# A change to a kernel

A Trainium2 kernel in Tile. Each change is traced through the code before it is run; then its result is given, and at the end why.

## The inputs

From the reference program:

~~~python
D_MODEL = 1024
BATCH = 1
SEQ = 1024
DEPTH = 1
D_MIX = D_MODEL
D_FOX = D_MIX // 2
D_RET = D_MIX - D_FOX
FOX_HEADS = 8
FOX_HEAD_DIM = D_FOX // FOX_HEADS
RET_HEADS = 4
RET_HEAD_DIM = D_RET // RET_HEADS
D_FF = 2816
BLOCK_Q = 128
RET_CHUNK = 128
ROPE_BASE = 10000.0
LN_EPS = 1e-5
N_MOD = 9
DEEPNORM_ALPHA = (2.0 * DEPTH) ** 0.25
DEEPNORM_BETA = (8.0 * DEPTH) ** -0.25
FFN_RES_WEIGHT = 0.5
SPLITS = [D_FOX, 2 * D_FOX, 3 * D_FOX, 3 * D_FOX + FOX_HEADS,
          3 * D_FOX + FOX_HEADS + D_RET, 3 * D_FOX + FOX_HEADS + 2 * D_RET,
          3 * D_FOX + FOX_HEADS + 3 * D_RET]
D_IN_PROJ = 3 * D_FOX + FOX_HEADS + 4 * D_RET
kernel_name = "fox_retnet_hymba_macaron_deepnorm_adaln"
_first_inputs = setup_inputs
_narrow_inputs = setup_inputs
~~~

The reference program's inputs, by name, type and shape:

~~~text
x: float32 [1, 1024, 1024]
c: float32 [1, 1024]
w_ada: float32 [1, 1024, 9216]
b_ada: float32 [1, 9216]
ffn1_w_gate: float32 [1, 1024, 2816]
ffn1_w_up: float32 [1, 1024, 2816]
ffn1_w_down: float32 [1, 2816, 1024]
ln1_g: float32 [1, 1024]
ln1_b: float32 [1, 1024]
w_in: float32 [1, 1024, 3592]
fox_b_f: float32 [1, 8]
ret_gn_g: float32 [1, 512]
ret_gn_b: float32 [1, 512]
w_o: float32 [1, 1024, 1024]
ln2_g: float32 [1, 1024]
ln2_b: float32 [1, 1024]
ffn2_w_gate: float32 [1, 1024, 2816]
ffn2_w_up: float32 [1, 1024, 2816]
ffn2_w_down: float32 [1, 2816, 1024]
ln3_g: float32 [1, 1024]
ln3_b: float32 [1, 1024]
~~~

## The kernel

This version passes the check below.

~~~python
from contextlib import ExitStack
import numpy as np
import concourse.bass as bass
import concourse.tile as tile
from concourse import mybir
from concourse.masks import make_identity
from concourse._compat import with_exitstack
F32 = mybir.dt.float32
F32R = mybir.dt.float32r
BF16 = mybir.dt.bfloat16
AF = mybir.ActivationFunctionType
ALU = mybir.AluOpType
AX = mybir.AxisListType
P = 128
D = 1024
S = 1024
KT = D // P
TT = S // P
DFF = 2816
NF = DFF // P
FB = 3
ALPHA = 2.0 ** 0.25
EPS = 1e-5
FOX_H, FOX_D = 8, 64
RET_H, RET_D = 4, 128
C_FQ, C_FK, C_FV, C_FL = 0, 512, 1024, 1536
C_RQ, C_RK, C_RV, C_RG = 1544, 2056, 2568, 3080
NEG = -3.0e38
WARM = 70
MOD_FROM = 2
FOX_BANKS = dict(a=2, s=3, t=2, o=1)
FOX_PER = [1.6, 1.6, 1.6, 5.0, 4.0, 2.0, 4, 4]
def shape_tables():
    half = RET_D // 2
    inv = (10000.0 ** (-np.arange(half, dtype=np.float64) / half)).astype(np.float32)
    ang = (np.arange(S, dtype=np.float32)[:, None] * inv[None, :]).astype(np.float32)
    cos = np.cos(ang.astype(np.float64)).astype(np.float32).T
    sin = np.sin(ang.astype(np.float64)).astype(np.float32).T
    cosT = np.concatenate([cos, cos], axis=0)
    sinT = np.concatenate([-sin, sin], axis=0)
    lg = np.log1p(-np.power(2.0, -5.0 - np.arange(RET_H)))
    idx = np.arange(P, dtype=np.float64)
    dT = np.where(idx[None, :] >= idx[:, None], 1.0, 0.0)[:, None, :] * np.exp(-lg[None, :] * (idx[:, None] + 1.0))[:, :, None]
    qdec = np.exp(lg[None, :] * (idx[:, None] + 1.0))
    kdec = np.exp(lg[None, :] * (P - 1.0 - idx[:, None]))
    cdec = np.exp(lg * P)
    tri = np.where(idx[None, :] >= idx[:, None], 1.0, 0.0)
    tabs = {"cosT": cosT, "sinT": sinT, "dT": dT, "qdec": qdec, "kdec": kdec, "tri": tri}
    return {n: np.ascontiguousarray(a.astype(np.float32)) for n, a in tabs.items()}, [float(np.float32(v)) for v in cdec]
@with_exitstack
def layer(ctx, tc, t, out, cdec):
    nc = tc.nc
    V, A, G, T, Q = nc.vector, nc.scalar, nc.gpsimd, nc.tensor, nc.sync
    cp = ctx.enter_context(tc.tile_pool(name="cp", bufs=1))
    mp = ctx.enter_context(tc.tile_pool(name="mp", bufs=1))
    dp = ctx.enter_context(tc.tile_pool(name="dp", bufs=1, space=bass.MemoryType.DRAM))
    psum = {}
    def open_psum(stack, name, **banks):
        psum["pool"] = stack.enter_context(tc.tile_pool(name=name, bufs=1, space=bass.MemoryType.PSUM))
        psum["banks"] = banks
    def f32(x):
        return x.bitcast(F32)
    def bank(tag):
        return psum["pool"].tile([P, 512], F32, tag=tag, name="ps_" + tag, bufs=psum["banks"][tag])
    def slot(tag, bufs, shape, dtype):
        return mp.tile(shape, dtype, tag=tag, name=tag, bufs=bufs)
    def hslot():
        return slot("hT", 16, [P, 2, 512], F32R)
    def accslot(shape=(P, 1024)):
        return slot("acc", 8, list(shape), F32)
    def rawslot(shape):
        return slot("raw", 2, shape, F32)
    def wslot(shape):
        return slot("w", 6, shape, F32R)
    def rowslot(shape=(P, 1024), dtype=F32):
        return slot("row", 2, list(shape), dtype)
    def gateslot():
        return slot("gate", 2, [P, 1024], F32)
    def tmpslot(dtype=F32):
        return slot("tmp", 2, [P, 512], dtype)
    def split(h, l, src, eng=None):
        A.copy(h, src)
        (eng or V).tensor_tensor(l, src, f32(h), ALU.subtract)
    open_psum(ctx, "psum", a=2, s=3, t=2, o=1)
    crow = slot("tmp", 2, [8, P], F32)
    Q.dma_start(crow, t["c"].rearrange("o (k p) -> (o k) p", p=P))
    rows = slot("tmp", 2, [72, P], F32)
    Q.dma_start(rows, t["b_ada"].rearrange("o (k p) -> (o k) p", p=P))
    ident = cp.tile([P, P], F32, name="ident")
    make_identity(nc, ident)
    ident_b = cp.tile([P, P], BF16, name="ident_b")
    V.tensor_copy(ident_b, ident)
    cmask = cp.tile([P, P], BF16, name="cmask")
    G.memset(cmask, 0.0)
    G.affine_select(out=cmask, in_=cmask, compare_op=ALU.is_ge, fill=NEG, base=0,
                    pattern=[[-1, P]], channel_multiplier=1)
    ones = cp.tile([P, P], F32, name="ones")
    V.memset(ones, 1.0)
    ones_r = cp.tile([P, P], F32R, name="ones_r")
    V.tensor_copy(ones_r, ones)
    neghalf = cp.tile([P, 8], F32, name="neghalf")
    V.memset(neghalf, -0.5)
    pt = bank("o")
    T.transpose(pt[:, :8], crow, ident[:8, :8])
    cact = cp.tile([P, 8], F32, name="cact")
    A.activation(cact, pt[:, :8], AF.Silu)
    cols = cp.tile([P, 72], F32, name="cols")
    pt = bank("o")
    T.transpose(pt[:, :72], rows, ident[:72, :72])
    V.tensor_copy(cols, pt[:, :72])
    def bcol(v):
        return cols[:, 8 * v:8 * v + 8]
    ln_cols = {}
    def load_ln_cols():
        names = ("ln1_g", "ln1_b", "ln2_g", "ln2_b")
        r = slot("tmp", 2, [32, P], F32)
        for i, nm in enumerate(names):
            Q.dma_start(r[8 * i:8 * i + 8, :], t[nm].rearrange("o (k p) -> (o k) p", p=P))
        pt = bank("t")
        T.transpose(pt[:, :32], r, ident[:32, :32])
        c = cp.tile([P, 32], F32, name="ln_c")
        V.tensor_copy(c, pt[:, :32])
        ln_cols.update({n: c[:, 8 * i:8 * i + 8] for i, n in enumerate(names)})
    w_ada = t["w_ada"][0]
    mods = {}
    def mod_psum(v, wide=None):
        acc = rowslot()
        for k in range(KT):
            yield
            for h in range(1 if wide else 2):
                hs = slice(h * 512, (h + 1) * 512) if not wide else slice(0, 1024)
                raw = wide() if wide else tmpslot()
                Q.dma_start(raw, w_ada[k * P:(k + 1) * P, v * D + hs.start:v * D + hs.stop])
                if k == 0:
                    V.tensor_scalar(acc[:, hs], raw, cact[:, 0:1], None, ALU.mult)
                else:
                    V.scalar_tensor_tensor(acc[:, hs], raw, cact[:, k:k + 1], acc[:, hs], ALU.mult, ALU.add)
        yield
        ah, al = wslot([P, 1024]), wslot([P, 1024])
        split(ah, al, acc)
        yield
        pms = []
        for h in range(2):
            hs = slice(h * 512, (h + 1) * 512)
            pm = bank("a")
            T.matmul(pm, ones_r, ah[:, hs], start=True, stop=False)
            T.matmul(pm, ones_r, al[:, hs], start=False, stop=True)
            pms.append(pm)
        return pms
    def mod_row(v, scale, key, wide=None):
        pms = yield from mod_psum(v, wide)
        br = rowslot()
        Q.dma_start(br, t["b_ada"][0, v * D:(v + 1) * D].partition_broadcast(P))
        gb = gateslot()
        for h, pm in enumerate(pms):
            hs = slice(h * 512, (h + 1) * 512)
            V.tensor_tensor(gb[:, hs], pm, br[:, hs], ALU.add)
        if scale != 1.0:
            A.mul(gb, gb, scale)
        mods[key] = gb
    def mod_kept(v, scale, dst):
        pms = yield from mod_psum(v)
        br = rowslot()
        Q.dma_start(br[0:1, :], t["b_ada"][:, v * D:(v + 1) * D])
        for h, pm in enumerate(pms):
            hs = slice(h * 512, (h + 1) * 512)
            V.tensor_tensor(br[0:1, hs], pm[0:1, :], br[0:1, hs], ALU.add)
        V.tensor_scalar(br[0:1, :], br[0:1, :], scale, None, ALU.mult)
        Q.dma_start(dst, br[0:1, :])
    def mod_affine(vsh, vsc, gname, bname, key):
        r16 = cp.tile([16, P], F32, tag="r16", name="r16", bufs=1)
        for i, v in enumerate((vsc, vsh)):
            pms = yield from mod_psum(v)
            row = rowslot()
            for h, pm in enumerate(pms):
                A.copy(row[0:1, h * 512:(h + 1) * 512], pm[0:1, :])
            Q.dma_start(r16[8 * i:8 * i + 8, :], row[0:1, :].rearrange("o (k p) -> o k p", p=P))
        pt = bank("o")
        T.transpose(pt[:, :16], r16, ident[:16, :16])
        sc = cp.tile([P, 8], F32, name=f"sc{vsc}")
        a = cp.tile([P, 8], F32, name=f"a{vsc}")
        b = cp.tile([P, 8], F32, name=f"b{vsc}")
        V.scalar_tensor_tensor(sc, pt[:, 0:8], 1.0, bcol(vsc), ALU.add, ALU.add)
        V.tensor_tensor(b, pt[:, 8:16], bcol(vsh), ALU.add)
        V.tensor_tensor(a, ln_cols[gname], sc, ALU.mult)
        V.tensor_tensor(sc, ln_cols[bname], sc, ALU.mult)
        V.tensor_tensor(b, b, sc, ALU.add)
        mods[key] = (a, b)
    def mod_stream(*gens):
        for g in gens:
            yield from g
    def step(stream, n, until=None):
        for _ in range(n):
            if next(stream, stream) is stream or until in mods:
                break
    late = [None] * 3
    def to_hT(src_blocks, a_col, b_col, dst, on_v=False):
        pt = bank("t")
        for i, blk in enumerate(src_blocks):
            late[2] = T.transpose(pt[:, i * P:(i + 1) * P], blk, ident).ins
        h = tmpslot()
        A.activation(dst[:, 0, :], pt, AF.Identity, bias=b_col, scale=a_col)
        if on_v:
            V.tensor_scalar(h, pt, a_col, b_col, ALU.mult, ALU.add)
        else:
            A.activation(h, pt, AF.Identity, bias=b_col, scale=a_col)
        return V.tensor_tensor(dst[:, 1, :], h, f32(dst[:, 0, :]), ALU.subtract)
    def load_w(srcs, nk=KT, k0=0, eng=None):
        n = sum(s.shape[1] for s in srcs)
        raw = rawslot([P, nk, n])
        c = 0
        for s in srcs:
            w = s.shape[1]
            Q.dma_start(raw[:, :, c:c + w], s[k0 * P:(k0 + nk) * P, :].rearrange("(k p) c -> p k c", p=P))
            c += w
        wh, wl = wslot([P, nk, n]), wslot([P, nk, n])
        split(wh, wl, raw, eng)
        return wh, wl
    def proj_mm(pb, w, hk, k):
        wh, wl = w
        T.matmul(pb, wh[:, k, :], hk[:, 0, :], start=k == 0, stop=False)
        T.matmul(pb, wh[:, k, :], hk[:, 1, :], start=False, stop=False)
        T.matmul(pb, wl[:, k, :], hk[:, 0, :], start=False, stop=k == KT - 1)
    def proj_T(hT, w, hf):
        pb = bank("a")
        for k in range(KT):
            proj_mm(pb, w, hT[k][hf], k)
        return pb
    def steps_T(hT, w, hf):
        pb = bank("a")
        for k in range(KT):
            proj_mm(pb, w, hT[k][hf], k)
            yield
        return pb
    def steps_rows(hT, ws, tt, n):
        hf, c0 = tt // 4, (tt % 4) * P
        pv = bank("a")
        for k in range(KT):
            wh, wl = (w[:, k % 4, :] for w in ws[k // 4])
            hh = hT[k][hf][:, 0, c0:c0 + P]
            hl = hT[k][hf][:, 1, c0:c0 + P]
            T.matmul(pv[:, :n], hh, wh, start=k == 0, stop=False)
            T.matmul(pv[:, :n], hh, wl, start=False, stop=False)
            T.matmul(pv[:, :n], hl, wh, start=False, stop=k == KT - 1)
            yield
        return pv
    def run(gen):
        while True:
            try:
                next(gen)
            except StopIteration as e:
                return e.value
    def row_bcast(name, scale):
        r = rowslot()
        Q.dma_start(r, t[name][0].partition_broadcast(P))
        if scale != 1.0:
            A.mul(r, r, scale)
        return r
    def stats(x):
        st = cp.tile([P, 2, 6], F32, tag="st", name="st", bufs=4)
        for h in range(2):
            V.bn_stats(st[:, h, :], x[:, h * 512:(h + 1) * 512])
        mv = cp.tile([P, 2], F32, tag="mv", name="mv", bufs=4)
        V.bn_aggr(mv, st)
        ve = cp.tile([P, 1], F32, tag="ve", name="ve", bufs=4)
        V.tensor_scalar_add(ve, mv[:, 1:2], EPS)
        rs = cp.tile([P, 1], F32, tag="rs", name="rs", bufs=4)
        late[1] = G.tensor_tensor(rs, ve, neghalf[:, 0:1], ALU.pow).ins
        return mv, rs
    def norm(x):
        mv, rs = stats(x)
        V.tensor_scalar(x, x, mv[:, 0:1], rs, ALU.subtract, ALU.mult)
    def affine_rows(x, gr, br):
        G.tensor_tensor(x, x, gr, ALU.mult)
        G.tensor_tensor(x, x, br, ALU.add)
    def new_hT():
        return [[None, None] for _ in range(KT)]
    def block_to_hT(acc, hf, k, a, b, hT):
        hT[k][hf] = hslot()
        to_hT([acc[4 * hf + i][:, k * P:(k + 1) * P] for i in range(4)], a[:, k:k + 1], b[:, k:k + 1], hT[k][hf], k % 2 == 1)
    def half_to_hT(acc, hf, a, b, hT):
        for k in range(KT):
            block_to_hT(acc, hf, k, a, b, hT)
    BLOCKS = [[3 * i, 3 * i + 1, 3 * i + 2] for i in range(6)] + [[18, 19, 20, 21]]
    def ffn(hT, wg, wu, wd, gate, acc, finish, fp, first={}, after=None):
        def load_down(j):
            raw = rawslot([P, 1024])
            Q.dma_start(raw, wd[j * P:(j + 1) * P, :])
            G.tensor_tensor(raw, raw, mods[gate], ALU.mult)
            wh = fp.tile([P, 1024], F32R, tag="wd", name="wd", bufs=8)
            wl = fp.tile([P, 1024], F32R, tag="wd", name="wd", bufs=8)
            split(wh, wl, raw)
            return wh, wl
        for bi, blk in enumerate(BLOCKS):
            fs, wds = [], []
            for j in blk:
                pre = first.get(j, [None, None])
                w = [load_w([m[:, j * P:(j + 1) * P]]) if p is None else None for m, p in zip((wg, wu), pre)]
                if after is not None:
                    after(j, 0)
                fj = []
                for hf in range(2):
                    if hf == 1 and bi == 0 and j == blk[-1]:
                        if after is not None:
                            after(j, 1)
                        wds = [load_down(i) for i in blk]
                    pg, pu = (p[hf] if p is not None else proj_T(hT, m, hf) for m, p in zip(w, pre))
                    s = fp.tile([P, 512], F32, tag="s", name="s", bufs=2)
                    A.activation(s, pg, AF.Silu)
                    V.tensor_tensor(s, s, pu, ALU.mult)
                    if after is not None:
                        after(j, 2)
                    ft = fp.tile([P, 2, 512], F32R, tag="f", name="f", bufs=8)
                    split(ft[:, 0, :], ft[:, 1, :], s)
                    fj.append(ft)
                fs.append(fj)
                if bi > 0:
                    wds.append(load_down(j))
            last_block = bi == len(BLOCKS) - 1
            for tt in range(TT):
                if after is not None:
                    after(blk[-1], 3)
                hf, c0 = tt // 4, (tt % 4) * P
                pb = [bank("s"), bank("t")]
                for i in range(len(blk)):
                    fh = fs[i][hf][:, 0, c0:c0 + P]
                    fl = fs[i][hf][:, 1, c0:c0 + P]
                    wh, wl = wds[i]
                    st, sp = i == 0, i == len(blk) - 1
                    for dh in range(2):
                        dsl = slice(dh * 512, (dh + 1) * 512)
                        T.matmul(pb[dh], fh, wh[:, dsl], start=st, stop=False)
                        T.matmul(pb[dh], fh, wl[:, dsl], start=False, stop=False)
                    for dh in range(2):
                        dsl = slice(dh * 512, (dh + 1) * 512)
                        T.matmul(pb[dh], fl, wh[:, dsl], start=False, stop=sp)
                for dh in range(2):
                    dsl = slice(dh * 512, (dh + 1) * 512)
                    late[0] = V.tensor_tensor(acc[tt][:, dsl], pb[dh], acc[tt][:, dsl], ALU.add).ins
                if last_block:
                    finish(tt)
    a1 = cp.tile([P, 8], F32, name="a1")
    b1 = cp.tile([P, 8], F32, name="b1")
    x = t["x"][0]
    hT1, hT2, hT3 = new_hT(), new_hT(), new_hT()
    acc = [accslot() for _ in range(TT)]
    res = dp.tile([TT, P, 1024], F32, name="res")
    g3row = dp.tile([1, 1024], F32, name="g3row")
    w_in = t["w_in"][0]
    with ExitStack() as ph:
        fp = ph.enter_context(tc.tile_pool(name="ffn1", bufs=1))
        wg, wu, wd = t["ffn1_w_gate"][0], t["ffn1_w_up"][0], t["ffn1_w_down"][0]
        pgu = {0: [[bank("a"), bank("a")], [bank("s"), bank("s")]], 1: [[bank("s"), bank("o")], None]}
        for _ in range(WARM):
            T.matmul(pgu[1][0][1][:, :P], ident_b, ident_b, start=True, stop=True)
        for j in range(KT):
            js = slice(j * P, (j + 1) * P)
            xr = fp.tile([P, 8, P], F32, tag="f", name="xr", bufs=8)
            Q.dma_start(xr, x[:, js].rearrange("(t p) c -> p t c", p=P))
            pm = bank("t")
            for i, (v, dst, extra) in enumerate(((0, b1, 0.0), (1, a1, 1.0))):
                wa = fp.tile([P, 8, P], F32, tag="wd" if v == 1 or j % 2 else "f", name="wa", bufs=8)
                last_dma = Q.dma_start(wa, w_ada[:, v * D + j * P:v * D + (j + 1) * P].rearrange("(k p) c -> p k c", p=P))
                if v == 0:
                    G.tensor_tensor(wa, wa, cact.unsqueeze(2).broadcast_to([P, 8, P]), ALU.mult)
                    G.tensor_tensor(wa[:, 0:4, :], wa[:, 0:4, :], wa[:, 4:8, :], ALU.add)
                    V.tensor_tensor(wa[:, 0:2, :], wa[:, 0:2, :], wa[:, 2:4, :], ALU.add)
                    ac = wa[:, 0, :]
                    V.tensor_tensor(ac, ac, wa[:, 1, :], ALU.add)
                else:
                    ac = fp.tile([P, P], F32, tag="s", name="ac", bufs=2)
                    for k in range(KT):
                        if k == 0:
                            V.tensor_scalar(ac, wa[:, 0, :], cact[:, 0:1], None, ALU.mult)
                        else:
                            V.scalar_tensor_tensor(ac, wa[:, k, :], cact[:, k:k + 1], ac, ALU.mult, ALU.add)
                T.matmul(pm[:, i:i + 1], ac, ones[:, 0:1], start=True, stop=True)
                V.tensor_scalar(dst[:, j:j + 1], pm[:, i:i + 1], bcol(v)[:, j:j + 1], extra, ALU.add, ALU.add)
            if j == 0:
                ws0 = [load_w([wg[:, 0:P]]), load_w([wu[:, 0:P]])]
            elif j == 1:
                ws0.append(load_w([wg[:, P:2 * P]]))
            for hf in range(2):
                hT1[j][hf] = hslot()
                last_op = to_hT([xr[:, 4 * hf + i, :] for i in range(4)], a1[:, j:j + 1], b1[:, j:j + 1], hT1[j][hf])
            for tt in range(TT):
                A.mul(acc[tt][:, js], xr[:, tt, :], ALPHA)
            for hf in range(2):
                for w, pb in zip(ws0, (pgu[0][0], pgu[0][1], pgu[1][0])):
                    if j == 1 and w is ws0[2]:
                        proj_mm(pb[hf], w, hT1[0][hf], 0)
                    if len(ws0) > 2 or w is not None:
                        proj_mm(pb[hf], w, hT1[j][hf], j)
        stream = mod_stream(mod_row(2, 0.5, "g1", lambda: fp.tile([P, 1024], F32, tag="wd", name="wa", bufs=8)), mod_affine(3, 4, "ln1_g", "ln1_b", "a2"),
                            mod_row(5, 1.0, "g2"), mod_affine(6, 7, "ln2_g", "ln2_b", "a3"),
                            mod_kept(8, 0.5, g3row))
        def after1(j, part):
            if part == 1:
                step(stream, 20 if "g1" not in mods else 0, "g1")
            elif j == 2 and part == 0:
                load_ln_cols()
                with tc.issue_after(last_dma.ins), tc.issue_after(last_op.ins):
                    step(stream, 4)
            elif j == 1 and part == 0:
                with tc.issue_after(last_dma.ins), tc.issue_after(last_op.ins):
                    step(stream, 6)
            elif j > 2 and part >= MOD_FROM:
                with tc.issue_after(late[0]):
                    step(stream, 1)
            if part == 0 and j == NF - 3:
                step(stream, 100)
                mods["g"] = row_bcast("ln1_g", ALPHA)
                mods["b"] = row_bcast("ln1_b", ALPHA)
        def finish1(tt):
            norm(acc[tt])
            if tt == 3:
                half_to_hT(acc, 0, *mods["a2"], hT2)
        ffn(hT1, wg, wu, wd, "g1", acc, finish1, fp, first=pgu, after=after1)
    mh = ctx.enter_context(ExitStack())
    vp = mh.enter_context(tc.tile_pool(name="vp", bufs=1))
    rq = mh.enter_context(tc.tile_pool(name="ret_late", bufs=1))
    fl_z = cp.tile([P, TT, FOX_H], F32, name="fl_z")
    bf = cp.tile([P, FOX_H], F32, name="bf")
    def fox_v(grp, vt):
        c0 = C_FV + grp * 256
        ws = [load_w([w_in[:, c0:c0 + 256]], nk=4, k0=4 * i, eng=G if grp == 0 else V) for i in range(2)]
        for tt in range(TT):
            pv = yield from steps_rows(hT2, ws, tt, 256)
            vt[grp, tt] = [vp.tile([P, 2, 64], F32R, tag="v", name="v", bufs=32) for _ in range(4)]
            for i, v in enumerate(vt[grp, tt]):
                hi, lo = v[:, i % 2, :], v[:, 1 - i % 2, :]
                A.copy(hi, pv[:, i * 64:(i + 1) * 64])
                V.tensor_tensor(lo, pv[:, i * 64:(i + 1) * 64], f32(hi), ALU.subtract)
    aug = dp.tile([64, S], F32, name="aug")
    def forget_rows():
        row = rowslot()
        ag = row[:, :512].rearrange("p (t h r) -> p t h r", h=FOX_H, r=8)
        e, u, chs = (row[:, o:o + 64].rearrange("p (t h) -> p t h", h=FOX_H) for o in (512, 576, 640))
        tri = row[:, 704:832]
        Q.dma_start(tri, t["tri"])
        V.scalar_tensor_tensor(e, fl_z, -1.0, fl_z, ALU.mult, ALU.min)
        A.activation(e, e, AF.Exp)
        V.tensor_scalar_add(u, e, 1.0)
        V.tensor_scalar_min(fl_z, fl_z, 0.0)
        V.scalar_tensor_tensor(e, u, -1.0, e, ALU.add, ALU.subtract)
        A.activation(u, u, AF.Ln)
        V.tensor_tensor(e, e, u, ALU.subtract)
        V.tensor_tensor(fl_z, fl_z, e, ALU.add)
        pre, cum = e, u
        V.memset(pre[:, 0, :], 0.0)
        for tt in range(1, TT):
            V.tensor_tensor(pre[:, tt, :], pre[:, tt - 1, :], fl_z[:, tt - 1, :], ALU.add)
        yield
        pc = bank("a")
        T.matmul(pc[:, :64], ones, pre.rearrange("p t h -> p (t h)"), start=True, stop=False)
        T.matmul(pc[:, :64], tri, fl_z.rearrange("p t h -> p (t h)"), start=False, stop=True)
        V.tensor_copy(cum, pc[:, :64].rearrange("p (t h) -> p t h", h=FOX_H))
        ch = chs.bitcast(F32R)
        V.tensor_copy(ch, cum)
        V.memset(ag, 1.0)
        V.tensor_copy(ag[:, :, :, 2], f32(ch))
        V.tensor_tensor(ag[:, :, :, 3], cum, f32(ch), ALU.subtract)
        V.tensor_scalar(ag[:, :, :, 4:6], ag[:, :, :, 2:4], -1.0, None, ALU.mult)
        yield
        for hf in range(2):
            pt = bank("t")
            for i in range(4):
                T.transpose(pt[:64, i * P:(i + 1) * P], ag[:, 4 * hf + i, :, :].rearrange("p h r -> p (h r)"), ident)
            tm = tmpslot()
            A.copy(tm[:64, :], pt[:64, :])
            Q.dma_start(aug[:, hf * 512:(hf + 1) * 512], tm[:64, :])
    with ExitStack() as ph:
        rp = ph.enter_context(tc.tile_pool(name="ret", bufs=1))
        dT = rp.tile([P, RET_H, P], F32, name="dT")
        kdec = rp.tile([P, RET_H], F32, name="kdec")
        qdec = rp.tile([P, RET_H], F32, name="qdec")
        cosT = rp.tile([P, S], F32, name="cosT")
        sinT = rp.tile([P, S], F32, name="sinT")
        def rotary(pb, hf, dst, scale):
            hs = slice(hf * 512, (hf + 1) * 512)
            sw = tmpslot()
            A.activation(sw[0:64, :], pb[64:128, :], AF.Copy, scale=scale)
            A.activation(sw[64:128, :], pb[0:64, :], AF.Copy, scale=scale)
            V.scalar_tensor_tensor(dst[:, hs], pb, scale, cosT[:, hs], ALU.mult, ALU.mult)
            G.tensor_tensor(sw, sw, sinT[:, hs], ALU.mult)
            V.tensor_tensor(dst[:, hs], dst[:, hs], sw, ALU.add)
        def ret_proj(h, between=iter(())):
            srcs = [w_in[:, c0 + h * P:c0 + (h + 1) * P] for c0 in (C_RV, C_RG)]
            if h == 1:
                srcs.append(w_in[:, C_FL:C_FL + FOX_H])
            n = sum(s.shape[1] for s in srcs)
            ws = [load_w(srcs, nk=4, k0=4 * i) for i in range(2)]
            if h == 0:
                Q.dma_start(cosT, t["cosT"])
                Q.dma_start(sinT, t["sinT"])
                Q.dma_start(dT, t["dT"])
                Q.dma_start(kdec, t["kdec"])
                Q.dma_start(qdec, t["qdec"])
                Q.dma_start(bf, t["fox_b_f"][0].partition_broadcast(P))
            rv = rq.tile([P, TT, P], F32, tag="rv", name="rv", bufs=2)
            rg = rq.tile([P, TT, P], F32, tag="rg", name="rg", bufs=2)
            qr = rp.tile([P, S], F32, tag="qr", name="qr", bufs=2)
            kr = rp.tile([P, S], F32, tag="kr", name="kr", bufs=2)
            def values(tts):
                for tt in tts:
                    pv = run(steps_rows(hT2, ws, tt, n))
                    A.copy(rv[:, tt, :], pv[:, 0:P])
                    A.activation(rg[:, tt, :], pv[:, P:2 * P], AF.Silu)
                    if h == 1:
                        V.tensor_tensor(fl_z[:, tt, :], pv[:, 2 * P:n], bf, ALU.add)
            if h > 0:
                values(range(TT))
                next(between, None)
            for c0, dst, scale in ((C_RQ, qr, 1.0), (C_RK, kr, RET_D ** -0.5)):
                w = load_w([w_in[:, c0 + h * P:c0 + (h + 1) * P]])
                if h == 0 and dst is qr:
                    values(range(4))
                    q = steps_T(hT2, w, 0)
                    for k in range(KT):
                        block_to_hT(acc, 1, k, *mods["a2"], hT2)
                        with tc.issue_after(late[2]):
                            next(q)
                    rotary(run(q), 0, dst, scale)
                    values(range(4, TT))
                else:
                    rotary(proj_T(hT2, w, 0), 0, dst, scale)
                rotary(proj_T(hT2, w, 1), 1, dst, scale)
                next(between, None)
            return rv, rg, qr, kr
        def ret_head(h, rv, rg, qr, kr):
            oh = rq.tile([P, TT, P], F32, tag="oh", name="oh", bufs=1)
            st = rq.tile([P, TT, 6], F32, tag="rst", name="rst", bufs=1)
            mv = rq.tile([P, TT, 2], F32, tag="rmv", name="rmv", bufs=1)
            state = None
            for b in range(2):
                ch = range(4 * b, 4 * b + 4)
                pst = bank("s")
                for i in ch:
                    cs = slice(i * P, (i + 1) * P)
                    T.matmul(pst[:, (i % 4) * P:(i % 4 + 1) * P], kr[:, cs], qr[:, cs], start=True, stop=True)
                sT = rp.tile([P, 4, P], F32, tag="sk", name="sT", bufs=3)
                V.tensor_tensor(sT, pst.rearrange("p (c i) -> p c i", i=P), dT[:, h, :].unsqueeze(1).broadcast_to([P, 4, P]),
                                ALU.mult)
                kvs = [i for i in ch if i < TT - 1]
                pk = bank("t")
                for i in kvs:
                    T.transpose(pk[:, (i % 4) * P:(i % 4 + 1) * P], kr[:, i * P:(i + 1) * P], ident)
                kd = rp.tile([P, 4, P], F32, tag="sk", name="kd", bufs=3)
                nk = len(kvs)
                A.activation(kd[:, :nk, :], pk[:, :nk * P].rearrange("p (c i) -> p c i", i=P), AF.Copy, scale=kdec[:, h:h + 1])
                pkv = bank("s")
                for i in kvs:
                    T.matmul(pkv[:, (i % 4) * P:(i % 4 + 1) * P], kd[:, i % 4, :], rv[:, i, :], start=True, stop=True)
                po = bank("o")
                for i in ch:
                    cs = slice((i % 4) * P, (i % 4 + 1) * P)
                    T.matmul(po[:, cs], sT[:, i % 4, :], rv[:, i, :], start=True, stop=i == 0)
                    if i > 0:
                        T.matmul(po[:, cs], qr[:, i * P:(i + 1) * P], state, start=False, stop=True)
                    if i < TT - 1:
                        ns = rp.tile([P, P], F32, tag="state", name="state", bufs=2)
                        if state is None:
                            V.tensor_copy(ns, pkv[:, cs])
                        else:
                            V.scalar_tensor_tensor(ns, state, cdec[h], pkv[:, cs], ALU.mult, ALU.add)
                        state = ns
                A.activation(oh[:, 4 * b:4 * b + 4, :], po.rearrange("p (c i) -> p c i", i=P), AF.Copy, scale=qdec[:, h:h + 1])
                for i in ch:
                    V.bn_stats(st[:, i, :], oh[:, i, :])
                    V.bn_aggr(mv[:, i, :], st[:, i, :])
            return oh, rg, mv
        def ret_out(h, oh, rg, mv):
            ve = rq.tile([P, TT], F32, tag="rve", name="rve", bufs=1)
            V.tensor_scalar_add(ve, mv[:, :, 1], EPS)
            rs = rq.tile([P, TT], F32, tag="rrs", name="rrs", bufs=1)
            G.tensor_tensor(rs, ve, neghalf, ALU.pow)
            gnr = [gn[:, i, h * P:(h + 1) * P] for i in range(2)]
            for b in range(2):
                bs = slice(4 * b, 4 * b + 4)
                for i in range(4 * b, 4 * b + 4):
                    V.tensor_scalar(oh[:, i, :], oh[:, i, :], mv[:, i, 0:1], rs[:, i:i + 1], ALU.subtract, ALU.mult)
                for gr, op in zip(gnr, (ALU.mult, ALU.add)):
                    G.tensor_tensor(oh[:, bs, :], oh[:, bs, :], gr.unsqueeze(1).broadcast_to([P, 4, P]), op)
                G.tensor_tensor(oh[:, bs, :], oh[:, bs, :], rg[:, bs, :], ALU.mult)
                pt = bank("t")
                for i in range(4):
                    T.transpose(pt[:, i * P:(i + 1) * P], oh[:, 4 * b + i, :], ident)
                for i in range(4):
                    A.copy(mix[4 * b + i][:, 4 + h, :], pt[:, i * P:(i + 1) * P])
        gn = rowslot((P, 2, 512))
        for i, nm in enumerate(("ret_gn_g", "ret_gn_b")):
            Q.dma_start(gn[:, i, :], t[nm][0].partition_broadcast(P))
        vt = {}
        cur = ret_proj(0)
        for tt in range(TT):
            with tc.issue_after(late[1]):
                affine_rows(acc[tt], mods["g"], mods["b"])
            A.dma_start(res[tt], acc[tt])
        mix = [accslot((P, KT, P)) for _ in range(TT)]
        for h in range(RET_H):
            head = ret_head(h, *cur)
            if h == RET_H - 1:
                break
            ret_out(h, *head)
            between = iter(())
            if h == 1:
                between = forget_rows()
                next(between)
            cur = ret_proj(h + 1, between)
        run(fox_v(1, vt))
    with ExitStack() as ph:
        xe = ph.enter_context(tc.tile_pool(name="fox", bufs=1))
        q2 = [xe.tile([P, S], F32R, name=f"q2_{i}") for i in range(2)]
        k2 = [xe.tile([P, S], F32R, name=f"k2_{i}") for i in range(2)]
        for i in range(2):
            V.memset(f32(q2[i][64:128, :]), 0.0)
            V.memset(f32(k2[i][64:128, :]), 0.0)
        SC = FOX_D ** -0.5
        LO, HI = slice(0, 64), slice(64, 128)
        def fox_proj(h, n, projs):
            q1 = xe.tile([P, S], F32R, tag="q1", name="q1", bufs=2)
            k1 = xe.tile([P, S], F32R, tag="k1", name="k1", bufs=2)
            qb, kb = q2[n % 2], k2[n % 2]
            w = load_w([w_in[:, c0 + h * 64:c0 + (h + 1) * 64] for c0 in (C_FQ, C_FK)], eng=G if n else V)
            Q.dma_start(f32(qb[64:68, :]), aug[8 * h:8 * h + 4, :])
            Q.dma_start(f32(kb[64:68, :]), aug[8 * h + 4:8 * h + 8, :])
            for hf in range(2):
                hs = slice(hf * 512, (hf + 1) * 512)
                pb = yield from steps_T(hT2, w, hf)
                A.activation(q1[LO, hs], pb[LO, :], AF.Copy, scale=SC)
                G.tensor_scalar(qb[LO, hs], f32(q1[LO, hs]), 1.0, 1.0, ALU.mult, ALU.mult)
                V.scalar_tensor_tensor(q1[HI, hs], pb[LO, :], SC, f32(q1[LO, hs]), ALU.mult, ALU.subtract)
                A.copy(k1[HI, hs], pb[HI, :])
                G.tensor_scalar(k1[LO, hs], f32(k1[HI, hs]), 1.0, 1.0, ALU.mult, ALU.mult)
                V.tensor_tensor(kb[LO, hs], pb[HI, :], f32(k1[HI, hs]), ALU.subtract)
            projs[n] = (q1, qb, k1, kb)
        projs = {}
        npt = [0]
        anchor = [None]
        def pull():
            with tc.issue_after(anchor[0]):
                if ready[0] > at[0]:
                    at[0] = next(rows)
                else:
                    next(stream, None)
        def fox_scores(n, c, i):
            q1, qb, k1, kb = projs[n]
            tt = 2 * c + i
            kl = (tt + 1) * P
            pr = rq.tile([P, TT, P], F32, tag=("rv", "rg")[i], name="p", bufs=2).rearrange("p t c -> p (t c)")
            ts_ = slice(tt * P, kl)
            nb = (kl + 511) // 512
            nm = xe.tile([P, 2], F32, tag="nm", name="nm", bufs=4)
            lsum = xe.tile([P, 2], F32, tag="lsum", name="lsum", bufs=4)
            banks = []
            for b in range(nb):
                ln_ = min(512, kl - b * 512)
                w = max(256, ln_)
                ks = slice(b * 512, b * 512 + w)
                pb = bank("s")
                diag = b == nb - 1
                T.matmul(pb[:, :w], q1[:, ts_], k1[:, ks], start=True, stop=False)
                T.matmul(pb[:, :w], qb[:, ts_], kb[:, ks], start=False, stop=not diag)
                if diag:
                    anchor[0] = T.matmul(pb[:, ln_ - P:ln_], ident_b, cmask, start=False, stop=True).ins
                V.tensor_reduce(nm[:, b:b + 1], pb[:, :ln_], AX.X, ALU.max, negate=True)
                banks.append((pb, ln_))
            if nb == 2:
                V.tensor_tensor(nm[:, 0:1], nm[:, 0:1], nm[:, 1:2], ALU.min)
            for b, (pb, ln_) in enumerate(banks):
                A.activation(pr[:, b * 512:b * 512 + ln_], pb[:, :ln_], AF.Exp, bias=nm[:, 0:1],
                             accum_out=lsum[:, b:b + 1])
            if nb == 2:
                V.tensor_tensor(lsum[:, 0:1], lsum[:, 0:1], lsum[:, 1:2], ALU.add)
            rl = xe.tile([P, 1], F32, tag="rl", name="rl", bufs=4)
            V.reciprocal(rl, lsum[:, 0:1])
            G.tensor_scalar(pr[:, :kl], pr[:, :kl], rl, 1.0, ALU.mult, ALU.mult)
            return pr
        def fox_turn(c, m, prs):
            pt = bank("t")
            npt[0] += 1
            pT = slot("gate" if npt[0] % 3 == 0 else "row", 2, [P, 2, 2, 256], F32R)
            for s in range(2):
                kt = 2 * m + s
                for i in range(2):
                    if kt <= 2 * c + i:
                        anchor[0] = T.transpose(pt[:, s * 256 + i * P:s * 256 + (i + 1) * P],
                                                prs[i][:, kt * P:(kt + 1) * P], ident).ins
            ptv = pt.rearrange("p (s q) -> p s q", s=2)
            if m < c:
                split(pT[:, 0, :, :], pT[:, 1, :, :], ptv)
            else:
                split(pT[:, 0, 0, :], pT[:, 1, 0, :], ptv[:, 0, :])
                split(pT[:, 0, 1, P:], pT[:, 1, 1, P:], ptv[:, 1, P:])
                G.memset(f32(pT[:, :, 1, :P]), 0.0)
            return pT
        def fox_values(h, c, m, po, pT):
            for s in range(2):
                kt = 2 * m + s
                vst = vt[h // 4, kt][h % 4].rearrange("p s d -> p (s d)")
                T.matmul(po[:, :256], vst, pT[:, 0, s, :], start=kt == 0, stop=False)
                T.matmul(po[:, :256], vst, pT[:, 1, s, :], start=False, stop=kt == 2 * c + 1)
        def fox_out(h, c, po):
            own, oth = (LO, HI) if h % 2 == 0 else (HI, LO)
            ot = tmpslot()
            A.copy(ot[own, :256], po[oth, :256])
            for i in range(2):
                V.tensor_tensor(mix[2 * c + i][own, h // 2, :], po[own, i * P:(i + 1) * P], ot[own, i * P:(i + 1) * P],
                                ALU.add)
        order = [4, 5, 6, 7, 0, 1, 2, 3]
        def ahead():
            for n in range(1, FOX_H):
                yield from fox_proj(order[n], n, projs)
                if n == 4:
                    yield from fox_v(0, vt)
        stream = ahead()
        run(fox_proj(order[0], 0, projs))
        ret_out(RET_H - 1, *head)
        wo = {}
        WO_ORDER = [4, 5, 6, 7, 2, 3, 0, 1]
        def load_wo():
            for n, k in enumerate(WO_ORDER):
                raw = rawslot([P, 2, 512])
                Q.dma_start(raw, t["w_o"][0][k * P:(k + 1) * P, :].rearrange("p (s c) -> p s c", s=2))
                wo[k] = (hslot(), hslot())
                split(*wo[k], raw, (G, V)[n % 2])
        def out_rows():
            for tt in range(TT):
                mh_, ml_ = wslot([P, KT, P]), wslot([P, KT, P])
                split(mh_, ml_, mix[tt])
                acc[tt] = accslot()
                Q.dma_start(acc[tt], res[tt])
                for dh in range(2):
                    dsl = slice(dh * 512, (dh + 1) * 512)
                    pb = bank("a")
                    for n, k in enumerate(WO_ORDER):
                        T.matmul(pb, mh_[:, k, :], wo[k][0][:, dh, :], start=n == 0, stop=False)
                        T.matmul(pb, mh_[:, k, :], wo[k][1][:, dh, :], start=False, stop=False)
                        T.matmul(pb, ml_[:, k, :], wo[k][0][:, dh, :], start=False, stop=n == KT - 1)
                        yield tt + (n == KT - 1 and dh == 1)
                    tm = tmpslot()
                    V.tensor_tensor(tm, pb, mods["g2"][:, dsl], ALU.mult)
                    V.tensor_tensor(acc[tt][:, dsl], acc[tt][:, dsl], tm, ALU.add)
                norm(acc[tt])
        units = [(n, c) for n in range(FOX_H - 2) for c in range(4)]
        units += [(n, c) for c in range(4) for n in (FOX_H - 2, FOX_H - 1)]
        PER = FOX_PER
        ready, at = [0], [0]
        rows = out_rows()
        nxt = [fox_scores(0, 0, i) for i in range(2)]
        owed = 0.0
        for u, (n, c) in enumerate(units):
            h, prs, nxt = order[n], nxt, []
            po = bank("o")
            pend = None
            todo = [0, 1] if u + 1 < len(units) else []
            if todo:
                while units[u + 1][0] not in projs:
                    next(stream)
            for m in range(c + 1):
                pT = fox_turn(c, m, prs)
                if todo:
                    nxt.append(fox_scores(*units[u + 1], todo.pop(0)))
                owed += PER[n]
                while owed >= 1.0:
                    pull()
                    owed -= 1.0
                if pend is not None:
                    fox_values(h, c, m - 1, po, pend)
                pend = pT
            while todo:
                nxt.append(fox_scores(*units[u + 1], todo.pop(0)))
            while any((h // 4, kt) not in vt for kt in range(2 * c + 2)):
                next(stream)
            fox_values(h, c, c, po, pend)
            fox_out(h, c, po)
            if not wo and FOX_H - 1 in projs:
                load_wo()
            if h == order[-1]:
                ready[0] = 2 * c + 2
        run(rows)
    mh.close()
    for hf in range(2):
        half_to_hT(acc, hf, *mods["a3"], hT3)
    g2r = row_bcast("ln2_g", ALPHA)
    b2r = row_bcast("ln2_b", ALPHA)
    for tt in range(TT):
        with tc.issue_after(late[1]):
            affine_rows(acc[tt], g2r, b2r)
    with ExitStack() as ph:
        fp = ph.enter_context(tc.tile_pool(name="ffn2", bufs=1))
        mods["g3"] = gateslot()
        Q.dma_start(mods["g3"], g3row[0].partition_broadcast(P))
        def after3(j, part):
            if j == 9 and part == 0:
                mods["g"] = row_bcast("ln3_g", 1.0)
                mods["b"] = row_bcast("ln3_b", 1.0)
        def finish3(tt):
            if tt < TT - 1:
                norm(acc[tt])
                affine_rows(acc[tt], mods["g"], mods["b"])
            else:
                mv, rs = stats(acc[tt])
                V.scalar_tensor_tensor(acc[tt], acc[tt], mv[:, 0:1], mods["g"], ALU.subtract, ALU.mult)
                V.scalar_tensor_tensor(acc[tt], acc[tt], rs, mods["b"], ALU.mult, ALU.add)
            A.dma_start(out[0, tt * P:(tt + 1) * P, :], acc[tt])
        ffn(hT3, t["ffn2_w_gate"][0], t["ffn2_w_up"][0], t["ffn2_w_down"][0], "g3", acc, finish3, fp, after=after3)
_INS = ["x", "c", "w_ada", "b_ada", "ffn1_w_gate", "ffn1_w_up", "ffn1_w_down", "ln1_g", "ln1_b",
        "w_in", "fox_b_f", "ret_gn_g", "ret_gn_b", "w_o", "ln2_g", "ln2_b",
        "ffn2_w_gate", "ffn2_w_up", "ffn2_w_down", "ln3_g", "ln3_b"]
def build(arrays):
    import concourse.bacc as bacc
    nc = bacc.Bacc("TRN2", target_bir_lowering=False, num_devices=1, dynamic_dma_scratch_size=1024)
    aps = {}
    for name, a in arrays.items():
        aps[name[3:-5]] = nc.dram_tensor(name, a.shape, mybir.dt.from_np(a.dtype), kind="ExternalInput").ap()
    out = nc.dram_tensor("out_0_dram", (1, S, D), F32, kind="ExternalOutput").ap()
    _, cdec = shape_tables()
    with tile.TileContext(nc, schedule_with_timeline_sim=True) as tc:
        layer(tc, aps, out, cdec)
    return nc
def kernel(**inputs):
    from concourse.bass_utils import run_bass_kernel_spmd
    tables, _ = shape_tables()
    arrays = {f"in_{n}_dram": np.ascontiguousarray(inputs[n]) for n in _INS}
    arrays.update({f"in_{n}_dram": a for n, a in tables.items()})
    nc = build(arrays)
    r = run_bass_kernel_spmd(nc, [arrays], core_ids=[0])
    return r.results[0]["out_0_dram"]
~~~

## The check

Each version is built for the chip and then run in the instruction-level simulator with its race detector on. The run must end, and the outputs must be finite and agree with the reference within bounds. A version can fail by a data race, a semaphore race, a deadlock, NaN or inf, wrong values, a read of memory that it has not written, or a refusal by the build. The simulator fills memory that was never written with NaN and refuses most reads of bytes that still belong to an earlier tile. Tile gives a tile its slot at its first write; tiles of one tag take their slots in the order in which the code first writes them, while other ready work may be reordered; a deadlock over slots is found when the kernel is built.

## Change 1, to the kernel above

~~~diff
--- before.py
+++ after.py
@@ -29,7 +29,7 @@
 WARM = 70
 MOD_FROM = 2
 FOX_BANKS = dict(a=2, s=3, t=2, o=1)
-FOX_PER = [1.6, 1.6, 1.6, 5.0, 4.0, 2.0, 4, 4]
+FOX_PER = [1.6,1.6,1.6,3,4,4,4,4]
 def shape_tables():
     half = RET_D // 2
     inv = (10000.0 ** (-np.arange(half, dtype=np.float64) / half)).astype(np.float32)
~~~

### Trace

1. The one hunk changes `FOX_PER`: entry 3 goes 5.0→3, entry 4 stays 4, entry 5 goes 2.0→4. No shape changes. It alters how often `pull()` advances `stream`. Touched by order are tags `q1`, `k1` (2 slots each), the fixed pairs `q2`/`k2`, PSUM tags `a` and `s` (3 banks), and `vt`, `load_wo` and `rows`.

2. Stream length. `steps_T` yields 8 times per half, so each `fox_proj` takes 16 yields; `fox_v(0)` takes 8×8=64. Heads n=1..4 take yields 1-64, `fox_v` 65-128, n=5 129-144, n=6 145-160, n=7 161-176. `projs[5]` is set at next 145, `projs[6]` at 161, `projs[7]` at 177. For n=7 the aug DMAs are emitted at 161, and the first `q1`/`k1` writes with the half-0 `qb`/`kb` writes at 169.

3. Heads 0-2 are unchanged. Six steps at 1.6 give 9 pulls, then `while units[u + 1][0] not in projs` forces 17 at unit (0,3). The remaining 39 pulls end head 2 at 56. The writes for n=2, 3, 4 start only after the scores of n-2 are emitted.

4. Head 3, ten steps at 3: 56→86. `projs[4]` arrives at 65, before (3,3) needs it.

5. Head 4. Does the slower head 3 starve `vt`? Unit (4,0) ends at 90 and needs 81; (4,1) ends at 98 and needs 97; (4,2) ends at 110 and needs 113, so `while any((h // 4, kt) not in vt ...)` forces three. At (4,3), 113 is forced to 145, then four steps of 4 reach 161. `vt` is closed by that loop.

6. Head 5, where 2.0 became 4. Scores for (5,c+1) are emitted in unit (5,c), one per step ahead of that step's pulls; in (5,0), which has a single step, score (5,1,1) follows them. Step 1 (5,0): next 165, with (5,1) scores emitted. Step 2, (5,1) m=0: score (5,2,0) emitted, then pulls to 169. So `A.activation(q1[LO, hs], ...)`, `A.copy(k1[HI, hs], ...)` and the V write of `kb[LO, hs]` for n=7 precede scores (5,2,1), (5,3,0) and (5,3,1) in the code. These still read n=5's `q1`, `k1` and the same `q2[1]`, `k2[1]`.

7. Does Tile merely delay those writes? Tile `k1` of n=7 needs the slot of n=5, freed after its last reader, the matmul `T.matmul(pb[:, :w], q1[:, ts_], k1[:, ks], start=True, stop=False)` of score (5,3,1). The second matmul of each block reads `kb[:, ks]`, so it must follow the earlier-coded V write of `kb`, which reads `f32(k1[HI, hs])` of n=7.

8. Could all the first matmuls run ahead, freeing the slot? Scores for tt=5, 6, 7 have nb=2, so the three remaining scores need six `s` banks, and the tag has three. The fourth bank must wait for the release of an earlier one. The earliest, block 0 of (5,2,1), is released only after its second matmul, its reduce and its Exp. That second matmul waits for n=7's `kb`, which waits for n=7's `k1`, which waits for (5,3,1), which needs banks five and six. The cycle closes for any reordering.

9. This must be squared with the passing code, which also reaches 161 at the end of (4,3). There entry 5 is 2.0, so 169 falls at step 4, (5,2) m=0, after score (5,3,0). Only (5,3,1) remains: two `s` banks out of three, so both first matmuls can be issued before the second ones and the slot frees. No bank cycle is forced. The early aug rows at 161 and overwritten low-order rows are a value hazard present in both versions; the printed lines do not give its size against the bounds.

10. Remaining places. `projs[7]` is set at step 4 of head 5, so `load_wo` runs after (5,2), with the stream exhausted and all `hT2` reads already coded. `rows` starts only when `ready` exceeds `at`, after head 7. Tag `a` is therefore not shared by both generators.

11. Ranking: the slot cycle between `k1` and the three `s` banks is met at build and does not depend on timing. Any value error from overwritten `q2`/`k2` rows would come only in a run that ends. The forecast is a deadlock found while building.

Verdict before the run: it deadlocks (chance of passing: 6 in 100).

### Result

The version deadlocked.

~~~text
DeadlockException: Deadlock detected!
Tile acc_10573 (needed by I-10574, InstDMACopy from kernel.py::732) is waiting for a slot of tag 'acc' (without tag= or offset=, a tile's tag is its name) of pool 'mp' (bufs=8); all of that tag's slots are held by acc_5879, acc_5880, acc_5881, acc_5882, acc_5883, acc_5884, acc_5885, acc_5886.
Tile q1_10057 (needed by I-10176, InstActivation from kernel.py::630) is waiting for a slot of tag 'q1' (without tag= or offset=, a tile's tag is its name) of pool 'fox' (bufs=2); all of that tag's slots are held by q1_9845, q1_9918.
Tile ps_s_10255 (needed by I-10256, InstMatmult from kernel.py::662) is waiting for a slot of tag 's' of pool 'psum' (bufs=3); all of that tag's slots are held by ps_s_10199, ps_s_10203, ps_s_10251.
Tile ps_t_10313 (needed by I-10315, InstMatmult from kernel.py::687) is waiting for a slot of tag 't' of pool 'psum' (bufs=2); all of that tag's slots are held by ps_t_10240, ps_t_10282.
Tile raw_11748 (needed by I-11749, InstDMACopy from kernel.py::214) is waiting for a slot of tag 'raw' (without tag= or offset=, a tile's tag is its name) of pool 'mp' (bufs=2); all of that tag's slots are held by raw_10371, raw_10377.
Tile hT_10374 (needed by I-10376, InstTensorTensor from kernel.py::83) is waiting for a slot of tag 'hT' (without tag= or offset=, a tile's tag is its name) of pool 'mp' (bufs=16); all of that tag's slots are held by hT_10337, hT_10338, hT_10343, hT_10344, hT_10349, hT_10350, hT_10355, hT_10356, hT_10361, hT_10362, hT_10367, hT_10368, hT_10373, hT_5603, hT_5616, hT_5629.
If the tiles on a line above must be live at the same time, raise bufs= for their tag or give some of them another tag.
  line 827, in kernel: nc = build(arrays)
  line 819, in build: with tile.TileContext(nc, schedule_with_timeline_sim=True) as tc:
~~~

## Trying a fix

Steps 6 to 8 found it. The message agrees: `q1_10057` waits on `q1_9845` and `q1_9918`, and `ps_s_10255` finds all three `s` banks held. Head 7 must be emitted after head 5's last score; a fence in `ahead()` also covers its early aug DMAs at 161.

~~~diff
--- before.py
+++ after.py
@@ -636,4 +636,5 @@
             projs[n] = (q1, qb, k1, kb)
         projs = {}
+        scored = set()
         npt = [0]
         anchor = [None]
@@ -676,4 +677,6 @@
             V.reciprocal(rl, lsum[:, 0:1])
             G.tensor_scalar(pr[:, :kl], pr[:, :kl], rl, 1.0, ALU.mult, ALU.mult)
+            if tt == TT - 1:
+                scored.add(n)
             return pr
         def fox_turn(c, m, prs):
@@ -711,4 +714,6 @@
         def ahead():
             for n in range(1, FOX_H):
+                while n > 1 and n - 2 not in scored:
+                    yield
                 yield from fox_proj(order[n], n, projs)
                 if n == 4:
~~~

Only n=7 meets a closed fence. It opens with score (5,3,1) at (5,2) m=1, before that step's pulls; 24 pulls remain in head 5 for 17 advances, so `projs[7]` is ready and `load_wo` follows (5,3). Every forced loop needs a head whose fence is already open, so none spins. No tile or bank is added. The remaining risk is another slot cycle from the slower heads 3 and 4, which the first message may have hidden. Chance of passing: 87 in 100.

The patched version passed the check.

The pass confirms that the deadlock is gone. It does not by itself show that the scores read their own rows, since the first version passed too. Of heads 3 and 4 only head 3 is pulled at a slower rate: entry 4 stays 4. It cures the fault and keeps all rates. "Head 7 must be emitted after head 5's last score" is too strong for the slots, as the first version's writes precede (5,3,1); the aug rows do need it. It gives up 16 pulls, which now advance nothing.

## Why change 1 failed

A slot frees only after its tile's last access, here its last reader; the message shows both `q1` slots still held. Before the change, `PER[5]` at 2.0 put 169 at (5,2) m=0, after (5,3,0). That left one two-bank score for three slots. The protection lay in code order alone, with no guard.

On a chip. The build stops while the instructions are being ordered, so no program exists and nothing reaches a chip.

The trace in hindsight. Steps 6 to 8 decided it; 161, 165, 169 and six banks recount correctly.

Step 7 is false in "The second matmul of each block reads `kb[:, ks]`, so it must follow the earlier-coded V write": the write at 169 covers columns 0-511, and block 1 starts at 512. For (5,2,1) and (5,3,0), the 512-1023 write comes later, at 177. Block 1 is held because its Exp needs `nm[:, 0:1]`, the minimum over both blocks.

Step 10 is false in "after head 7": `ready[0]` becomes 2 after unit (7,0).

Step 9's value hazard is in the first version too: n=7's aug rows are coded at 161, before scores (5,1) to (5,3). That run still met the bounds; the size of the error was not measured. The patched version codes those rows after (5,3,1), so the hazard is gone from it.

To carry over. When a change alters how fast a generator is pulled, recount at which step it rewrites a two-slot or alternating buffer. Then check that the scores of the old owner coded after that step fit in the PSUM slots, counting banks held by a result shared across blocks. A build that finishes does not show that those scores still read their own rows.
